# A change to a kernel

A Trainium2 kernel in raw Bass. Each change is traced through the code before it is run; then its result is given, and at the end why.

## The inputs

From the reference program:

~~~python
D_MODEL = 1024
BATCH = 1
SEQ = 512
DEPTH = 1
PLE_DIM = 256
HEAD_DIM = 64
A_Q_HEADS = 8
A_KV_HEADS = 2
A_GROUP = A_Q_HEADS // A_KV_HEADS
A_WINDOW = 128
B_HEADS = 8
B_PATTERNS = ((128, 1), (512, 4), (2048, 16))
N_HEADS_TOTAL = A_Q_HEADS + B_HEADS
A_Q = A_Q_HEADS * HEAD_DIM
A_KV = A_KV_HEADS * HEAD_DIM
B_W = B_HEADS * HEAD_DIM
D_IN = A_Q + 2 * A_KV + 3 * B_W
D_MIX = A_Q + B_W
D_FF = 2816
NUM_BUCKETS = 32
MAX_DISTANCE = 2048
BLOCK = 128
EPS = 1e-6
NEG_INF = -1e30
DEPTH_2 = 2
CTX_LEN = 256
GRID_W = 64
FOURIER_WIDTH = D_MODEL // 4
N_FOURIER_HEADS = 4
FOURIER_HEAD_DIM = FOURIER_WIDTH // N_FOURIER_HEADS
V_HEAD_DIM = 64
QK_NOPE_DIM = 64
QK_ROPE_DIM = 32
QK_HEAD_DIM = QK_NOPE_DIM + QK_ROPE_DIM
N_MLA_HEADS = (D_MODEL - FOURIER_WIDTH) // V_HEAD_DIM
MLA_WIDTH = N_MLA_HEADS * V_HEAD_DIM
Q_LORA_RANK = 384
KV_LORA_RANK = 128
MIX_WIDTH = FOURIER_WIDTH + MLA_WIDTH
IN_PROJ_WIDTH = FOURIER_WIDTH + Q_LORA_RANK + KV_LORA_RANK + QK_ROPE_DIM
def setup_inputs(seed=0):
    out = dict(first_inputs(seed))
    for name, value in second_inputs(seed + 1).items():
        if name != "x":
            out[name + "_2"] = value
    return out
def setup_inputs(seed=0):
    import zlib
    import numpy as np
    out = dict(_drawn_inputs(seed))
    spreads = {}
    factors = {'sinks': 8.0,
     'ffn2_pre_g': 2.878,
     'ffn2_post_g': 4.119,
     'ple_pre_g': 5.462,
     'ctx_2': 7.904,
     'c_ctx_2': 2.847,
     'b_ada_2': 3.662,
     'g_mix_2': 8.0,
     'b_fourier_2': 8.0,
     'g_q_a_2': 8.0,
     'w_q_b_2': 3.04,
     'g_kv_a_2': 8.0,
     'g_ffn_2': 8.0,
     'b_dw_2': 8.0,
     'g_final_2': 2.829}
    for name, (base, spread) in spreads.items():
        noise = np.random.default_rng([zlib.crc32(name.encode()), seed]).standard_normal(out[name].shape)
        drawn = base * np.exp(spread * noise) if base else spread * noise
        out[name] = __import__('jax').numpy.asarray(drawn.astype(out[name].dtype))
    for name, factor in factors.items():
        out[name] = (out[name] * factor).astype(out[name].dtype)
    return out
~~~

## The kernel

This version passes the check below. Parts that the changes do not touch are left out, as marked.

~~~python
from contextlib import ExitStack
import math
import numpy as np
import concourse.bass as bass
from concourse import mybir
F32 = mybir.dt.float32
F32R = mybir.dt.float32r
ALU = mybir.AluOpType
ACT = mybir.ActivationFunctionType
AX_X = mybir.AxisListType.X
P = 128
D = 1024
KD = D // P
TL, TC = 512, 256
DFF = 2816
KF = DFF // P
SLAB = 8 * P
RAW = 2
HL = 4
BODY = 4
HD = 64
N_BUCKETS = 32
NTAB = 640
NEG = -1e30
EPS = 1e-6
MLA_H, NOPE, ROPE = 12, 64, 32
MLA_SCALE = (NOPE + ROPE) ** -0.5
NMOD = 48
def bucket_tables():
# ... lines 30 to 32 left out
    half = N_BUCKETS // 2
# ... lines 34 to 65 left out
class Cols:
    def __init__(self):
        self.at, self.n = {}, 0
    def add(self, name, tiles):
        self.at[name] = self.n
        self.n += tiles
# ... lines 72 to 80 left out
class Role:
    def __init__(self, sem, primed=0):
        self.sem, self.n, self.primed = sem, primed, primed
    def span(self, units):
        s = Span(self.sem, self.n)
        self.n += units
        return s
class Span:
    def __init__(self, sem, base):
        self.sem, self.base = sem, base
# ... lines 91 to 100 stand in the diff
        fn(k % body, k // body)
def build(nc, d):
    ctx = ExitStack()
    with ctx:
# ... lines 105 to 107 left out
        def sb(name, shape, dt=F32, at=None):
            size = int(np.prod(shape[1:])) * 4
            if at is None:
                at = place["next"]
                place["next"] += (size + 31) // 32 * 32
                assert place["next"] <= top, name
            return nc.alloc_sbuf_tensor_at(name, shape, dt, offset=at)
        KB = 1024
# ... lines 116 to 134 left out
        XN = place["next"]
        xnh = sb("xnh", [P, KD, TL], F32R)
        xnl = sb("xnl", [P, KD, TL], F32R)
        HM = place["next"]
        hmh = sb("hmh", [P, KF, TL], F32R)
        hml = sb("hml", [P, KF, TL], F32R)
        SH = place["next"]
        sil = sb("sil", [P, TL])
# ... lines 143 to 153 stand in the diff
        f_hm = sb("f_hm", [P, KD, TL], at=HM + 72 * KB)
        nt2 = {k: sb("nt2_" + k, s, at=HM + o * KB) for k, s, o in
               (("sq", [P, 1, TL], 68), ("rstd", [P, TL], 70), ("tmp", [P, 1, TL], 86))}
        silu_c = sb("silu_c", [P, 2, D], at=CX)
# ... lines 158 to 161 left out
        tab = sb("tab", [P, 4, NTAB // 2], at=HM + 108 * KB)
# ... lines 163 to 171 left out
        sg = sb("sg", [P, KD, TL], at=HM)
        p_raw = sb("p_raw", [P, 2, TL], at=HM + 36 * KB)
        ph = sb("ph", [P, 2, TL], F32R, at=HM + 40 * KB)
        pl = sb("pl", [P, 2, TL], F32R, at=HM + 44 * KB)
# ... lines 176 to 194 left out
        yout = sb("yout", [P, KD, TL], at=XN)
        ps = ctx.enter_context(nc.psum_tensor("ps", [P, 8, TL], F32))
# ... lines 197 to 211 left out
        for name, primed in (
# ... lines 213 to 215 left out
                ("x", 0), ("xp", 0), ("cx", 4), ("fsb", 0), ("sq", 0), ("acc", 0), ("ss", 0), ("std", 0), ("rstd", 0),
                ("tmp", 0), ("xn_hi", 0), ("xn", 0), ("upd", 0), ("ev_a", 4), ("ev_d", 4),
                ("qst", 0), ("S", 0), ("mx", 0), ("negm", 0), ("exp", 0), ("rinv", 0),
                ("PT", 0), ("cp_a", 0), ("cp_d", 0), ("pv", 0), ("o", 0),
# ... lines 220 to 226 stand in the diff
            count[kind] += n
            return b
        def col(name, n=0):
            return cols[:, bass.ds(COLS.at[name] + n, 1)]
        hi_done, lo_done, used = r["slab_hi"].span(0), r["slab_lo"].span(0), r["slab_used"].span(0)
        def load(e, s0, i):
            e.wait_ge(*lo_done.on(s0 + BODY * i - RAW))
            e.dma_start(raw[:, s0 % RAW, :], d["ws"][bass.ds(s0 + BODY * i, 1)].rearrange("a p n -> (a p) n")) \
                .then_inc(raw_full[s0 % RAW], 16)
        def split_hi(e, s0, i=0):
            if isinstance(i, int) and s0 + BODY * i >= count["slabs"]:
                return
            e.wait_ge(raw_full[s0 % RAW], 16 * (s0 // RAW + 1) + 16 * (BODY // RAW) * i)
            e.wait_ge(*used.on(s0 + BODY * i - HL))
            e.activation(whi[:, s0 % HL, :], raw[:, s0 % RAW, :], ACT.Copy).then_inc(hi_done.sem, 1)
        def split_lo(e, s0, i=0):
            if isinstance(i, int) and s0 + BODY * i >= count["slabs"]:
                return
            e.wait_ge(*hi_done.on(s0 + BODY * i))
            e.tensor_tensor(wlo[:, s0 % HL, :], raw[:, s0 % RAW, :], whi[:, s0 % HL, :].bitcast(F32),
                            ALU.subtract).then_inc(lo_done.sem, 1)
        def slab(s0):
            return whi[:, s0 % HL, :], wlo[:, s0 % HL, :]
        def ring_act(e, base, n, evac=lambda j, i: None):
            def step(j, i):
                e.wait_ge(*used.on(base + BODY * i + j))
                evac(j, i)
                split_hi(e, base + j + HL, i)
            units(e, n, BODY, step)
        def ring_dve(e, base, n, evac=lambda j, i: None):
            def step(j, i):
                e.wait_ge(*used.on(base + BODY * i + j))
                evac(j, i)
                split_lo(e, base + j + HL, i)
            units(e, n, BODY, step)
        def ring_pe(e, base, n, mms):
            def step(j, i):
                e.wait_ge(*lo_done.on(base + BODY * i + j))
                mms(j, i, *slab(base + j)).then_inc(used.sem, 1)
            units(e, n, BODY, step)
        def mm3(e, out, a, b, start, stop):
            e.matmul(out, a[0], b[0], start=start, stop=False, skip_group_check=True)
            e.matmul(out, a[0], b[1], start=False, stop=False, skip_group_check=True)
            return e.matmul(out, a[1], b[0], start=False, stop=stop, skip_group_check=True)
        def blk(pair, b, n=P):
            return tuple(w[:, b * n:(b + 1) * n] for w in pair)
        def dense(e, out, w, acts, T, kb=KD, wait_k=None):
            for k in range(kb):
                if wait_k is not None:
                    wait_k(k)
# ... lines 277 to 282 stand in the diff
            LOADS = 6
            def __init__(self):
                self.const = r["const"].span(4)
                self.negs = r["negs"].span(1)
                self.silu = r["silu_c"].span(1)
                self.first = None
                self.mm, self.relx = r["tab_mm"].span(1), r["relx"].span(1)
                self.tsb = r["tab_sb"].span(1)
            def wait(self, e):
                e.wait_ge(s_setup, 16 * self.LOADS)
            def pool(self, e):
# ... lines 294 to 301 left out
                self.wait(e)
                e.tensor_copy(relx[:].rearrange("b (h r) -> b h r", r=16),
                              rel[:].unsqueeze(2).broadcast_to([N_BUCKETS + 1, 16, 16])).then_inc(self.relx.sem, 1)
            def act(self, e):
                for c in range(2):
                    load_x(e, c)
                for dst, src in ((cols[:], d["cols"]), (onehot[:], d["onehot"]), (rel[0:N_BUCKETS, :], d["rel_bias"]),
                                 (ident[:], d["ident"]), (negs[:, 0:8], d["sinks"].partition_broadcast(P)),
                                 (negs[:, 8:16], d["no_sinks"].partition_broadcast(P))):
# ... lines 311 to 327 stand in the diff
                m, a, b = ((0, 0, 3), (0, 3, 6), (0, 6, 8), (1, 0, 3), (1, 3, 6), (1, 6, 8))[part]
                src = tab[:, 2 * m:2 * m + 2, :].rearrange("p c x -> p (c x)").unsqueeze(1)
                dst = d["tables"][m].rearrange("h (r i) x -> (h r) i x", r=16)
                e.dma_start(dst[:, a:b, :], src.broadcast_to([P, b - a, NTAB])).then_inc(s_tab, 16)
            def pe(self, e):
                e.wait_ge(*self.const.on(3))
            def pe_rest(self, e):
                self.wait(e)
                e.wait_ge(*self.relx.on(0))
                for m in range(2):
                    for c in range(2):
                        mm = e.matmul(ps[:, 2 * m + c, 0:320], relx[:, P * m:P * m + P],
                                      onehot[:, m, c * 320:(c + 1) * 320], start=True, stop=True)
# ... lines 341 to 362 stand in the diff
                for n in range(first, self.n if last is None else last):
                    self.ready(e, n)
                    if n >= 4:
                        e.wait_ge(*self.ss.on(n - 4))
                    e.activation(self.t["sq"][:, n % 4, 0:self.T], self.srcs[n], ACT.Square).then_inc(self.sq.sem, 1)
            def pe_stats(self, e, first=0, last=None):
                for n in range(first, self.n if last is None else last):
                    e.wait_ge(*self.sq.on(n))
                    e.matmul(ps[:, self.bank, 0:self.T], ones[:], self.t["sq"][:, n % 4, 0:self.T], start=n == 0,
                             stop=n == self.n - 1, skip_group_check=True).then_inc(self.ss.sem, 1)
            def act_std(self, e, half=False):
                e.wait_ge(*self.ss.on(self.n - 1))
                f = 4.0 if half else 1.0
                e.activation(self.t["rstd"][:, 0:self.T], ps[:, self.bank, 0:self.T], ACT.Sqrt,
                             scale=f / self.dim, bias=eps[:, int(half):int(half) + 1]).then_inc(self.std.sem, 1)
# ... lines 378 to 383 stand in the diff
                    e.activation(self.outs[0][:, n, 0:self.T], self.t["tmp"][:, n % 2, 0:self.T], ACT.Identity,
                                 bias=self.shift(n)).then_inc(self.hi.sem, 1)
            def dve_tiles(self, e):
                e.wait_ge(*self.rs.on(0))
                def lo(n):
                    e.wait_ge(*self.hi.on(n))
                    e.scalar_tensor_tensor(out=self.outs[1][:, n, 0:self.T], in0=self.t["tmp"][:, n % 2, 0:self.T],
                                           scalar=self.shift(n), in1=self.outs[0][:, n, 0:self.T].bitcast(F32),
                                           op0=ALU.add, op1=ALU.subtract).then_inc(self.out.sem, 1)
# ... lines 393 to 395 left out
                    e.scalar_tensor_tensor(out=self.t["tmp"][:, n % 2, 0:self.T], in0=self.srcs[n],
                                           scalar=self.gain(n), in1=self.t["rstd"][:, 0:self.T],
                                           op0=ALU.mult, op1=ALU.mult).then_inc(self.tmp.sem, 1)
# ... lines 399 to 407 left out
        class Modulation:
            def __init__(self, l):
                self.l, self.first = l, take("ada", NMOD)
                self.prod, self.prod_d = r["prod"].span(NMOD), r["prod_d"].span(NMOD)
                self.acc = r["mod_acc"].span(2 * NMOD)
                self.mod, self.gain = r["mod"].span(1), r["gain"].span(4)
# ... lines 414 to 428 left out
            def finish(self, e):
                e.wait_ge(*self.acc.on(2 * NMOD - 1))
                l, c = self.l, COLS.at[f"b_ada{self.l}"]
                e.tensor_tensor(mod[:, l], mod[:, l], cols[:, c:c + NMOD].unsqueeze(2).broadcast_to([P, NMOD, 2]),
                                ALU.add).then_inc(self.mod.sem, 1)
                e.wait_ge(*self.mod.on(0))
                for st in range(2):
                    for w, (g0, g) in enumerate(((8, "g_mix"), (32, "g_ffn"))):
                        c = COLS.at[f"{g}{l}"]
                        e.scalar_tensor_tensor(out=gains[:, l, st, w, :], in0=mod[:, l, g0:g0 + KD, st], scalar=1.0,
                                               in1=cols[:, c:c + KD], op0=ALU.add, op1=ALU.mult) \
                            .then_inc(self.gain.sem, 1)
        class Tiles:
            def __init__(self, units_):
                self.units = units_
            def on(self, n):
# ... lines 445 to 524 stand in the diff
                if conv is not None:
                    self.yg, self.yv = r["yg"].span(KF), r["yv"].span(KF)
                    self.cg, self.cv = r["cg"].span(2 * KF), r["cv"].span(2 * KF)
            def pe(self, e):
                T, acts = self.T, (xnh, xnl)
# ... lines 530 to 538 stand in the diff
                def hid(m, q):
                    e.wait_ge(*self.h.on(m))
                    e.activation(hmh[:, bass.ds(m, 1), 0:T].rearrange("p a t -> p (a t)"), hbuf[:, q, 0:T],
                                 ACT.Copy).then_inc(self.h_hi.sem, 1)
                def evac(j, i):
                    q, m = j // 2, 2 * i + j // 2
# ... lines 545 to 551 stand in the diff
                        return
                    l = self.conv
                    y, ro, off = (yg, self.yg, 0) if j % 2 == 0 else (yv, self.yv, KF)
# ... lines 555 to 557 left out
                    if j % 2 == 1:
                        e.wait_ge(*self.cg.on(2 * m + 1))
                        e.wait_ge(*self.h.on(m - 1))
                        e.activation(sil[:, 0:T], yg[:, q, 0:T], ACT.Silu, bias=col(f"b_dw{l}", m)) \
                            .then_inc(self.sil.sem, 1)
                        split_hi(e, self.base + j + HL, i)
                        hid(m, q)
                def step(j, i):
                    e.wait_ge(*used.on(self.base + BODY * i + j))
# ... lines 567 to 569 left out
                    if self.mods is not None:
                        self.mods.act(e, BODY * i + j, j % 2)
                units(e, 2 * KF, BODY, step)
            def pool(self, e):
                if self.mods is not None:
# ... lines 575 to 587 stand in the diff
                    dst = (slice(None), bass.ds(m, 1), slice(0, T))
                    e.tensor_tensor(hml[dst].rearrange("p a t -> p (a t)"), hbuf[:, q, 0:T],
                                    hmh[dst].rearrange("p a t -> p (a t)").bitcast(F32),
                                    ALU.subtract).then_inc(self.h_lo.sem, 1)
                def conv(j, m, q):
# ... lines 593 to 595 left out
                    for k, (o, s, w) in enumerate(((slice(1, T), slice(0, T - 1), f"w_dw0{l}"),
# ... lines 597 to 599 left out
                        e.scalar_tensor_tensor(out=y[:, q, o], in0=ps[:, j, s], scalar=col(w, m + off), in1=y[:, q, o],
                                               op0=ALU.mult, op1=ALU.add).then_inc(dn.sem, 1)
                def step(j, i):
                    q, m = j // 2, 2 * i + j // 2
                    e.wait_ge(*used.on(self.base + BODY * i + j))
                    if self.conv is not None:
# ... lines 606 to 612 stand in the diff
                        else:
                            e.wait_ge(*self.cv.on(2 * m + 1))
                            make_h(m, q, yv[:, q, 0:T])
# ... lines 616 to 624 stand in the diff
            SH = KF // 2
            def __init__(self, T, gu, stream=None, gate=None, x_role=None):
                self.T, self.gu, self.gate = T, gu, gate
# ... lines 628 to 641 left out
            def bank(self, n):
# ... lines 643 to 687 left out
            def update(self, e, hf):
                xs, T = self.stream
# ... lines 690 to 692 left out
            def dve(self, e):
                def step(hf, b, j, i, k):
# ... lines 695 to 703 left out
                    if self.guest is not None and hf == 1 and isinstance(k, int) and k == 2:
                        self.guest.dve_rstd(e)
                        self.guest.dve_tiles(e)
                self.halves(e, step)
# ... lines 708 to 716 stand in the diff
                        e.wait_ge(*down.fsb.on(n))
# ... lines 718 to 724 stand in the diff
                self.down.pe(e)
                self.post.pe(e)
# ... lines 727 to 739 left out
        class Attention:
            def __init__(self, heads, tt, tiles, q, k, v, qst, p, pt, mix, dk, scale, ready, q0=0, kslot=None,
# ... lines 742 to 878 left out
            def __init__(self, mix, n, tt, outs, ready):
                self.mix, self.n, self.tt = mix, n, tt
                self.outs, self.ready = outs, ready
                self.mm, self.hi, self.out = r["mt_mm"].span(n), r["mt_hi"].span(n), r["mt"].span(n)
# ... lines 883 to 901 left out
        class Mixer1:
            EARLY, N, H, STEPS = 5, len(IN1), 16, 18
            BANKS = ((7,), (5,), (2,), (7,), (5,), (2,), (5,), (7,), (2, 5), (2, 5), (7, 5), (7, 5), (7,), (5,), (7,), (7,),
# ... lines 905 to 1161 left out
            def combine(self, e, h):
# ... lines 1163 to 1165 left out
                for u, qt, bank_done in self.order(h):
                    first, n = self.keys(h, qt)
                    at, g0 = self.p_at(h, qt), (3 - qt + first) * P
                    e.wait_ge(*self.S.on(bank_done))
                    e.tensor_tensor_reduce(out=sp[h % 2][:, at:at + n], in0=self.s_ap(h, qt), in1=strip[h % 2][:, g0:g0 + n],
                                           scale=-0.125, scalar=negs[:, h:h + 1], op0=ALU.add, op1=ALU.min,
# ... lines 1172 to 1226 left out
        class OutProj:
            guest = None
            def __init__(self, T, acts, ready, stream=None, gate=None, x_role=None):
                self.T, self.acts, self.ready, self.stream, self.gate = T, acts, ready, stream, gate
                self.base = take("slabs", KD)
                self.out = r["ev_a"].span(KD) if gate is None else r[x_role].span(KD)
            def pe(self, e):
                self.ready(e)
                def mms(j, i, hi, lo):
                    k = BODY * i + j
                    e.wait_ge(*self.out.on(k - 4))
                    return dense(e, ps[:, j, 0:self.T], (hi, lo), self.acts, self.T)
# ... lines 1239 to 1243 left out
            def act(self, e):
# ... lines 1245 to 1251 left out
                def evac(j, i):
                    n = BODY * i + j
                    e.activation(f_hm[:, bass.ds(n, 1), :].rearrange("p a t -> p (a t)"), ps[:, j, :],
                                 ACT.Identity, bias=col("b_out", n)).then_inc(self.out.sem, 1)
                ring_act(e, self.base, KD, evac)
            def dve(self, e):
                if self.gate is None:
                    return ring_dve(e, self.base, KD)
                xs, T = self.stream
                def evac(j, i):
                    n = BODY * i + j
                    xa = xs[:, bass.ds(n, 1), 0:T].rearrange("p a t -> p (a t)")
                    e.scalar_tensor_tensor(out=xa, in0=ps[:, j, 0:T], scalar=self.gate(n), in1=xa, op0=ALU.mult,
                                           op1=ALU.add).then_inc(self.out.sem, 1)
                ring_dve(e, self.base, KD, evac)
# ... lines 1267 to 1289 stand in the diff
                            mm = mm3(e, ps[:, n, :], blk(slab(self.base + KD + s), 2 * n + k), (ph[:, k, :], pl[:, k, :]),
                                     k == 0, k == 1)
                        mm.then_inc(self.e.sem if n < 3 else used.sem, 1)
            def act(self, e):
                e.wait_ge(*self.mods.gain.on(3))
# ... lines 1295 to 1320 stand in the diff
        class LatentIn:
            def __init__(self, T, xn, key0, rotate, full):
                self.T, self.tt, self.xn, self.key0, self.rotate, self.full = T, T // P, xn, key0, rotate, full
# ... lines 1324 to 1329 left out
            def cq_ready(self, e, c):
                e.wait_ge(*self.cq.on(c if self.full else 0))
            def pe(self, e):
                T, acts = self.T, (xnh, xnl)
# ... lines 1334 to 1389 left out
        class Fourier:
            def __init__(self, l, T, inp, nq, nkv):
# ... lines 1392 to 1474 left out
            def __init__(self, norm):
                self.norm = norm
# ... lines 1477 to 1486 left out
            def __init__(self, T, norm, rotate, four):
                self.T, self.norm, self.rotate, self.four = T, norm, rotate, four
                self.base = take("slabs", MLA_H // 2)
                self.a = r["ev_a"].span(MLA_H)
                self.v = r["q_add"].span(MLA_H if rotate else 0)
                self.rot = r["rot"].span(2 * MLA_H if rotate else 0)
# ... lines 1493 to 1531 left out
            def __init__(self, T, norm, key0, after=None):
                self.T, self.tt, self.norm, self.key0, self.after = T, T // P, norm, key0, after
                self.base = take("slabs", 2)
                n = MLA_H // 2 + self.tt
                self.vt = r["vt"].span(self.tt)
                self.a, self.v = r["ev_a"].span(n), r["ev_d"].span(n)
# ... lines 1538 to 1605 left out
        class Final:
            def __init__(self, ready):
                self.norm = Norm([x[:, n, :] for n in range(KD)], ready, TL, D, nt, lambda n: col("g_final", n),
                                 plain=yout)
# ... lines 1610 to 1621 left out
        class Keys:
            def __init__(self, l, x_ready, host):
# ... lines 1624 to 1646 left out
        class Mixer:
            def __init__(self, l, st, x_ready, std_free=lambda e: None, host=None):
                T, xs, key0 = ((TL, x, 0), (TC, cx, TL))[st]
# ... lines 1650 to 1652 left out
                zero = lambda n: col("zero", n)
# ... lines 1654 to 1665 left out
                def ready(e):
                    q_ready(e)
                    e.wait_ge(*kv.a.on(MLA_H // 2 + kv.tt - 1))
                    e.wait_ge(*kv.v.on(MLA_H // 2 + kv.tt - 1))
                    e.wait_ge(s_krope, 16 * spread)
# ... lines 1671 to 1678 left out
                acts = [(xnh[:, k, 0:T], xnl[:, k, 0:T]) for k in range(2)] + \
# ... lines 1680 to 1711 left out
        class LatentFfn:
            def __init__(self, l, st, x_done, host=None, whole=False):
# ... lines 1714 to 1720 stand in the diff
                self.gu.pe(e)
                self.down.pe(e)
# ... lines 1723 to 1730 left out
        setup = Setup()
        tables_view = d["tables"]
        strips_view = [bass.AP(tables_view.tensor, P * NTAB * h + P - 1, [[NTAB - 1, P], [1, TL]]) for h in range(16)]
        after = lambda sp: (lambda e, n: e.wait_ge(*sp.on(n)))
        ffn1 = Ffn(0, "ffn1_pre_g", "ffn1_post_g", lambda e, n: e.wait_ge(x_full[n // 2], 16), None)
        first_pre = ffn1.pre
        setup.first = first_pre.norm
        pre1 = PreNorm((x, TL), after(ffn1.post.out), lambda n: col("attn_pre_g", n), lambda n: col("zero", n), ffn1.post)
        mix1 = Mixer1(pre1.out)
        outp = OutProj(TL, [(q1[:, 2 * c, :], q1[:, 2 * c + 1, :]) for c in range(KD)],
# ... lines 1741 to 1749 stand in the diff
        c_ffn = LatentFfn(0, 1, c_mix.out.out, host=x_mix0.out)
        x_ffn0 = LatentFfn(0, 0, x_mix0.out.out, host=c_ffn.down, whole=True)
        c_kv = Keys(1, after(c_ffn.down.out), host=x_ffn0.down)
        x_mix1 = Mixer(1, 0, after(x_ffn0.down.out), host=c_kv.kv)
        x_ffn1 = LatentFfn(1, 0, x_mix1.out.out)
        last = Final(after(x_ffn1.down.out))
# ... lines 1756 to 1867 left out
    T = (TL, TC)[st]
# ... lines 1869 to 1956 left out
~~~

## The check

Each version is built for the chip and then run in the instruction-level simulator with its race detector on. The run must end, and the outputs must be finite and agree with the reference within bounds. A version can fail by a data race, a semaphore race, a deadlock, NaN or inf, wrong values, a read of memory that it has not written, or a refusal by the build. The simulator fills memory that was never written with NaN and refuses most reads of bytes that still belong to an earlier tile. The race detector takes semaphore waits and drains, with what follows from them, as order. Queue order serves between TensorE's matmuls and transposes, except in the row-tile case below; on another engine it does not order a compute instruction's write after an earlier compute instruction's read, whatever the distance. It also counts as data races, when nothing orders them, two engines on one PSUM bank and 32-partition quadrant, reads included; two matmuls from different row tiles of one tiling mode into one bank and quadrant; and two Pool instructions in which different Q7 cores both read or both write the same 16 partitions, the cores being counted from each operand's start partition. A wait on an engine's compute instruction covers its earlier compute instructions. Most reads of SBUF or PSUM bytes last written under another tensor's name are refused, padding included.

## Change 1, to the kernel above

~~~diff
--- before.py
+++ after.py
@@ -91,10 +91,12 @@
     def on(self, k):
         v = self.base + k + 1
         return self.sem, max(v, 0) if isinstance(v, int) else v
-def units(e, n, body, fn):
+def units(e, n, body, fn, peel=0):
+    for k in range(peel * body):
+        fn(k % body, k // body)
     full = n // body if n // body >= 2 else 0
     if full:
-        with e.Fori(0, full) as i:
+        with e.Fori(peel, full) as i:
             for j in range(body):
                 fn(j, i)
     for k in range(full * body, n):
@@ -143,11 +145,15 @@
         hbuf = sb("hbuf", [P, 2, TL])
         RP = place["next"]
         rope = sb("rope", [P, TL])
+        r2 = sb("r2", [P, TL], at=HM + 98 * KB)
+        gate = sb("gate", [P, TL], at=HM + 100 * KB)
+        up = sb("up", [P, TL], at=HM + 102 * KB)
         yg = sb("yg", [P, 2, TL], at=AR)
         yv = sb("yv", [P, 2, TL], at=AR + 4 * KB)
         rstd = sb("rstd", [P, TL], at=SH)
         tmp = sb("tmp", [P, 2, TL], at=SH + 2 * KB)
         nt = dict(sq=sb("nt_sq", [P, 4, TL], at=HM + 60 * KB), rstd=rstd, tmp=tmp)
+        nt_r2 = dict(nt, rstd=r2)
         fsb = sb("fsb", [P, 4, TL], at=XN)
         pn_ffn = dict(sq=sb("pf_sq", [P, 4, TL], at=XN + 8 * KB), rstd=rstd, tmp=tmp)
         pn_hm = dict(sq=sb("ph_sq", [P, 4, TL], at=HM + 48 * KB), rstd=rstd, tmp=tmp)
@@ -220,7 +226,7 @@
                 ("in_hi", 0), ("va_hi", 0), ("va_lo", 0), ("in_lo", 0), ("vz", 0), ("negs", 0), ("cmb", 0), ("snk", 0), ("scl", 0), ("pt_hi", 0), ("pt_lo", 0), ("o_hi", 0),
                 ("mt_mm", 0), ("mt_hi", 0), ("mt", 0), ("fin_hi", 0), ("fin", 0), ("pq_hi", 0), ("pq", 0),
                 ("f_mm", 0), ("f_hi", 0), ("f", 0), ("four_hi", 0), ("four", 0), ("cq", 0), ("kr", 0),
-                ("rot", 0), ("q_add", 0), ("vt", 0), ("p_hi", 0), ("p_lo", 0), ("e", 0), ("sg", 4), ("y", 0), ("yout", 0)):
+                ("rot", 0), ("q_add", 0), ("vt", 0), ("p_hi", 0), ("p_lo", 0), ("e", 0), ("sg", 4), ("gs", 4), ("us", 0), ("y", 0), ("yout", 0)):
             r[name] = Role(sem(name), primed)
         def take(kind, n):
             b = count[kind]
@@ -277,6 +283,14 @@
                 act = acts[k] if isinstance(acts, list) else tuple(a[:, k, 0:T] for a in acts)
                 mm = mm3(e, out, blk(w, k), act, k == 0, k == kb - 1)
             return mm
+        def dense_and_sums(e, out, w, pre):
+            norm = pre.norm
+            for at, k in enumerate(norm.order):
+                e.wait_ge(*norm.out.on(at))
+                mm = mm3(e, out, blk(w, k), (xnh[:, k, :], xnl[:, k, :]), at == 0, at == KD - 1)
+                if at < KD - 1:
+                    norm.pe_stats(e, at, at + 1)
+            return mm
         def load_x(e, c):
             e.dma_start(x[:, 2 * c:2 * c + 2, :], d["xT"][:, 2 * c:2 * c + 2, :]).then_inc(x_full[c], 16)
         class Setup:
@@ -311,17 +325,18 @@
                     e.dma_start(dst, src).then_inc(s_setup, 16)
                 e.dma_start(silu_c[:], d["c"].partition_broadcast(P)).then_inc(s_cload, 16)
                 e.wait_ge(*self.const.on(3))
-                self.first.act_squares(e)
+                self.wait(e)
                 for s in range(RAW):
+                    self.first.act_scaled(e, 4 * s, 4 * s + 4)
                     split_hi(e, s)
+                    if s == 0:
+                        e.wait_ge(*self.mm.on(0))
+                        e.activation(tab[:], ps[:, 0:4, 0:NTAB // 2], ACT.Copy, scale=8.0).then_inc(self.tsb.sem, 1)
             def act_rest(self, e):
-                self.wait(e)
-                e.wait_ge(*self.mm.on(0))
-                e.activation(tab[:], ps[:, 0:4, 0:NTAB // 2], ACT.Copy, scale=8.0).then_inc(self.tsb.sem, 1)
                 e.wait_ge(*self.tsb.on(0))
-                self.first.act_hi(e)
                 for s in range(RAW, HL):
                     split_hi(e, s)
+            def act_conditioning(self, e):
                 e.wait_ge(s_cload, 16)
                 e.activation(silu_c[:], silu_c[:], ACT.Silu).then_inc(self.silu.sem, 1)
             def act_store(self, e, part):
@@ -341,22 +356,27 @@
                 mm.then_inc(self.mm.sem, 1)
                 e.wait_ge(*self.tsb.on(0))
             def dve(self, e):
+                self.wait(e)
                 for s in range(RAW):
+                    for n in range(4 * s, 4 * s + 4):
+                        self.first.dve_scaled(e, n)
                     split_lo(e, s)
             def dve_rest(self, e):
                 for s in range(RAW, HL):
                     split_lo(e, s)
                 e.tensor_scalar(negs[:], negs[:], -1.0, None, ALU.mult).then_inc(self.negs.sem, 1)
         class Norm:
-            def __init__(self, srcs, ready, T, dim, t, gain=None, shift=None, outs=None, plain=None, bank=4):
-                self.bank = bank
+            def __init__(self, srcs, ready, T, dim, t, gain=None, shift=None, outs=None, plain=None, bank=4, order=None):
+                self.bank, self.order = bank, order or range(len(srcs))
                 self.srcs, self.ready, self.T, self.dim, self.t = srcs, ready, T, dim, t
                 self.gain, self.shift, self.outs, self.plain = gain, shift, outs, plain
                 n = self.n = len(srcs)
                 self.sq, self.ss = r["sq"].span(n), r["ss"].span(n)
                 self.std, self.rs = r["std"].span(1), r["rstd"].span(1)
                 if outs is not None:
-                    self.tmp, self.hi, self.out = r["tmp"].span(n), r["xn_hi"].span(n), r["xn"].span(n)
+                    self.hi, self.out = r["xn_hi"].span(n), r["xn"].span(n)
+                    if t is not nt_r2:
+                        self.tmp = r["tmp"].span(n)
                 if plain is not None:
                     self.out = r["yout"].span(n)
             def act_squares(self, e, first=0, last=None):
@@ -378,6 +398,20 @@
             def dve_rstd(self, e):
                 e.wait_ge(*self.std.on(0))
                 e.reciprocal(self.t["rstd"][:, 0:self.T], self.t["rstd"][:, 0:self.T]).then_inc(self.rs.sem, 1)
+            def act_scaled(self, e, first=0, last=None):
+                for at in range(first, self.n if last is None else last):
+                    n = self.order[at]
+                    self.ready(e, n)
+                    e.activation(self.outs[0][:, n, :], self.srcs[n], ACT.Copy, scale=self.gain(n)).then_inc(self.hi.sem, 1)
+                    if at >= 4:
+                        e.wait_ge(*self.ss.on(at - 4))
+                    e.activation(self.t["sq"][:, at % 4, :], self.srcs[n], ACT.Square).then_inc(self.sq.sem, 1)
+            def dve_scaled(self, e, at):
+                n = self.order[at]
+                e.wait_ge(*self.hi.on(at))
+                e.scalar_tensor_tensor(out=self.outs[1][:, n, :], in0=self.srcs[n], scalar=self.gain(n),
+                                       in1=self.outs[0][:, n, :].bitcast(F32), op0=ALU.mult,
+                                       op1=ALU.subtract).then_inc(self.out.sem, 1)
             def act_hi(self, e):
                 for n in range(self.n):
                     e.wait_ge(*self.tmp.on(n))
@@ -445,80 +479,94 @@
                 sp, k = self.units[n]
                 return sp.on(k)
         class PreNorm:
-            def __init__(self, stream, ready, gain, shift, post=None, std_free=lambda e: None, host=None, whole=False):
+            def __init__(self, stream, ready, gain, shift, post=None, std_free=lambda e: None, host=None, whole=False,
+                         late=False):
                 xs, T = stream
-                self.norm = Norm([xs[:, n, 0:T] for n in range(KD)], ready, T, D, pn_ffn if whole else nt, gain, shift,
-                                 (xnh, xnl))
+                self.late = late
+                self.norm = Norm([xs[:, n, 0:T] for n in range(KD)], ready, T, D,
+                                 nt_r2 if late else pn_ffn if whole else nt, gain, shift, (xnh, xnl),
+                                 order=post.order if late and post else None)
                 self.out, self.std_free = self.norm.out, std_free
                 self.stats, self.tiles = host is None, not whole
+                if late and post is not None:
+                    post.next = self.norm
                 if host is not None:
                     self.host, host.guest = host, self.norm
             def act(self, e):
                 if self is first_pre:
+                    setup.act_rest(e)
                     self.norm.act_std(e)
-                elif self.stats:
+                    return setup.act_conditioning(e)
+                if self.late:
+                    self.norm.act_scaled(e)
+                    return self.norm.act_std(e)
+                if self.stats:
                     self.norm.act_squares(e)
                     self.std_free(e)
                     self.norm.act_std(e)
-                if self is first_pre:
-                    setup.act_rest(e)
-                elif self.tiles:
+                if self.tiles:
                     self.norm.act_hi(e)
             def pe(self, e):
+                if self is first_pre:
+                    setup.pe_rest(e)
+                if self.late:
+                    return
                 if self.stats:
                     self.norm.pe_stats(e)
-                if self is first_pre:
-                    setup.pe_rest(e)
                 if not self.tiles:
                     e.wait_ge(*self.host.out.on(KD - 1))
             def dve(self, e):
+                if self is first_pre:
+                    setup.dve_rest(e)
                 if self.stats:
                     self.norm.dve_rstd(e)
-                if self is first_pre:
-                    setup.wait(e)
-                if self.tiles:
+                if self.tiles and not self.late:
                     self.norm.dve_tiles(e)
-                if self is first_pre:
-                    setup.dve_rest(e)
         class PostNorm:
-            POOL = (1, 3, 5)
-            def __init__(self, srcs, ready, t, gain, half, early=0):
+            def __init__(self, srcs, ready, t, gain, half, early=0, order=tuple(range(KD))):
                 self.norm = Norm(srcs, ready, TL, D, t, gain)
-                self.half, self.early, self.gain = half, early, gain
+                self.half, self.early, self.gain, self.order, self.next = half, early, gain, order, None
+                self.POOL = (order[1], order[3], order[5])
                 self.upd = r["upd"].span(KD)
                 on_dve, on_pool = r["x"].span(KD - len(self.POOL)), r["xp"].span(len(self.POOL))
-                dve_tiles = [n for n in range(KD) if n not in self.POOL]
+                dve_tiles = [n for n in order if n not in self.POOL]
                 self.out = Tiles([(on_pool, self.POOL.index(n)) if n in self.POOL else (on_dve, dve_tiles.index(n))
                                   for n in range(KD)])
             def act(self, e):
                 self.norm.act_squares(e, self.early)
                 self.norm.act_std(e, self.half)
             def add(self, e, n):
-                e.wait_ge(*self.upd.on(n))
-                e.tensor_tensor(x[:, n, :], x[:, n, :], self.norm.t["tmp"][:, n % 2, :], ALU.add) \
+                at = self.order.index(n)
+                e.wait_ge(*self.upd.on(at))
+                e.tensor_tensor(x[:, n, :], x[:, n, :], self.norm.t["tmp"][:, at % 2, :], ALU.add) \
                     .then_inc(self.out.units[n][0].sem, 1)
             def pe(self, e):
                 self.norm.pe_stats(e)
             def pool(self, e):
                 for n in self.POOL:
-                    if n > 1:
-                        e.wait_ge(*self.out.on(n - 2))
                     self.add(e, n)
             def dve(self, e):
                 m = self.norm
                 m.dve_rstd(e)
                 e.wait_ge(*m.rs.on(0))
-                for n in range(KD):
-                    if n >= 2:
-                        e.wait_ge(*self.out.on(n - 2))
-                    e.scalar_tensor_tensor(out=m.t["tmp"][:, n % 2, :], in0=m.srcs[n], scalar=self.gain(n),
+                for at, n in enumerate(self.order):
+                    if at >= 2:
+                        e.wait_ge(*self.out.on(self.order[at - 2]))
+                    e.scalar_tensor_tensor(out=m.t["tmp"][:, at % 2, :], in0=m.srcs[n], scalar=self.gain(n),
                                            in1=m.t["rstd"][:], op0=ALU.mult, op1=ALU.mult).then_inc(self.upd.sem, 1)
-                    if n >= 1 and n - 1 not in self.POOL:
-                        self.add(e, n - 1)
-                self.add(e, KD - 1)
+                    if at >= 1 and self.order[at - 1] not in self.POOL:
+                        self.add(e, self.order[at - 1])
+                    if at >= 2 and self.next is not None:
+                        self.next.dve_scaled(e, at - 2)
+                self.add(e, self.order[KD - 1])
+                if self.next is not None:
+                    self.next.dve_scaled(e, KD - 2)
+                    self.next.dve_scaled(e, KD - 1)
         class GateUp:
-            def __init__(self, T, xn, conv=None, mods=None):
-                self.T, self.xn, self.conv, self.mods = T, xn, conv, mods
+            def __init__(self, T, pre, conv=None, mods=None):
+                self.T, self.pre, self.xn, self.conv, self.mods = T, pre, pre.out, conv, mods
+                if pre.late:
+                    self.gs, self.us = r["gs"].span(KF), r["us"].span(KF)
                 self.base = take("slabs", 2 * KF)
                 self.sil, self.h = r["sil"].span(KF), r["h"].span(KF)
                 self.h_hi, self.h_lo = r["h_hi"].span(KF), r["h_lo"].span(KF)
@@ -530,9 +578,21 @@
                 def mms(j, i, hi, lo):
                     if j % 2 == 0:
                         e.wait_ge(*self.h.on(2 * i + j // 2 - 2))
+                    if self.pre.late:
+                        if j == 0 and isinstance(i, int):
+                            return dense_and_sums(e, ps[:, j, :], (hi, lo), self.pre)
+                        mm = dense(e, ps[:, j, :], (hi, lo), acts, T)
+                        return mm
                     mm = dense(e, ps[:, j, 0:T], (hi, lo), acts, T,
                                wait_k=(lambda k: e.wait_ge(*self.xn.on(k))) if j == 0 else None)
                     return mm
+                if self.pre.late:
+                    def first(j, i):
+                        e.wait_ge(*lo_done.on(self.base + BODY * i + j))
+                        mms(j, i, *slab(self.base + j)).then_inc(used.sem, 1)
+                        if j == 0 and isinstance(i, int):
+                            self.pre.norm.pe_stats(e, KD - 1)
+                    return units(e, 2 * KF, BODY, first, 1)
                 ring_pe(e, self.base, 2 * KF, mms)
             def act(self, e):
                 T = self.T
@@ -545,7 +605,8 @@
                     if self.conv is None:
                         if j % 2 == 0:
                             e.wait_ge(*self.h.on(m - 1))
-                            e.activation(sil[:, 0:T], ps[:, j, 0:T], ACT.Silu).then_inc(self.sil.sem, 1)
+                            e.wait_ge(*self.gs.on(m))
+                            e.activation(sil[:, 0:T], gate[:], ACT.Silu).then_inc(self.sil.sem, 1)
                         else:
                             split_hi(e, self.base + j + HL, i)
                             hid(m, q)
@@ -575,13 +636,13 @@
                     self.mods.pool(e)
             def dve(self, e):
                 T = self.T
-                def make_h(m, q, up):
+                def make_h(m, q, val):
                     e.wait_ge(*self.sil.on(m))
                     e.wait_ge(*self.h_lo.on(m - 2))
                     if self.conv is None:
-                        e.tensor_tensor(hbuf[:, q, 0:T], sil[:, 0:T], up, ALU.mult).then_inc(self.h.sem, 1)
+                        e.tensor_tensor(hbuf[:, q, 0:T], sil[:, 0:T], val, ALU.mult).then_inc(self.h.sem, 1)
                     else:
-                        e.scalar_tensor_tensor(out=hbuf[:, q, 0:T], in0=up, scalar=col(f"b_dw{self.conv}", m + KF),
+                        e.scalar_tensor_tensor(out=hbuf[:, q, 0:T], in0=val, scalar=col(f"b_dw{self.conv}", m + KF),
                                                in1=sil[:, 0:T], op0=ALU.add, op1=ALU.mult).then_inc(self.h.sem, 1)
                 def lo(m, q):
                     e.wait_ge(*self.h_hi.on(m))
@@ -606,7 +667,9 @@
                         conv(j, m, q)
                     if j % 2 == 1:
                         if self.conv is None:
-                            make_h(m, q, ps[:, j, 0:T])
+                            e.tensor_tensor(up[:], ps[:, j, :], r2[:], ALU.mult).then_inc(self.us.sem, 1)
+                            e.wait_ge(*self.us.on(m))
+                            make_h(m, q, up[:])
                             if self.mods is not None:
                                 self.mods.dve(e, BODY * i + j, j % 2)
                             split_lo(e, self.base + j + HL, i)
@@ -616,9 +679,14 @@
                             split_lo(e, self.base + j + HL, i)
                         lo(m, q)
                     else:
+                        if self.conv is None:
+                            e.wait_ge(*self.sil.on(m - 1))
+                            e.tensor_tensor(gate[:], ps[:, j, :], r2[:], ALU.mult).then_inc(self.gs.sem, 1)
                         if self.mods is not None:
                             self.mods.dve(e, BODY * i + j, j % 2)
                         split_lo(e, self.base + j + HL, i)
+                if self.pre.late:
+                    e.wait_ge(*self.pre.norm.rs.on(0))
                 units(e, 2 * KF, BODY, step)
         class Down:
             guest = None
@@ -708,9 +776,9 @@
                 if self.gate is not None:
                     self.update(e, 1)
         class Ffn:
-            def __init__(self, l, pre_gain, post_gain, ready, post):
-                self.pre = PreNorm((x, TL), ready, lambda n: col(pre_gain, n), lambda n: col("zero", n), post)
-                gu = self.gu = GateUp(TL, self.pre.out, mods=Modulation(l))
+            def __init__(self, l, pre_gain, post_gain, ready, post, order=tuple(range(KD))):
+                self.pre = PreNorm((x, TL), ready, lambda n: col(pre_gain, n), lambda n: col("zero", n), post, late=True)
+                gu = self.gu = GateUp(TL, self.pre, mods=Modulation(l))
                 down = self.down = Down(TL, gu)
                 def f_ready(e, n):
                     if n < 4:
@@ -718,7 +786,7 @@
                     else:
                         e.wait_ge(*used.on(down.base + 2 * Down.SH - 1))
                 srcs = [fsb[:, n, :] if n < 4 else ps[:, n - 4, :] for n in range(KD)]
-                self.post = down.post = PostNorm(srcs, f_ready, pn_ffn, lambda n: col(post_gain, n), True, 4)
+                self.post = down.post = PostNorm(srcs, f_ready, pn_ffn, lambda n: col(post_gain, n), True, 4, order)
             def pe(self, e):
                 self.pre.pe(e)
                 self.gu.pe(e)
@@ -1267,23 +1335,28 @@
                 if self.guest is not None:
                     self.guest.dve_rstd(e)
         class Embed:
-            def __init__(self, xn, mods):
-                self.xn, self.mods = xn, mods
+            def __init__(self, pre, mods):
+                self.pre, self.mods = pre, mods
+                self.gs = r["gs"].span(KD)
                 self.base = take("slabs", 10)
                 self.e = r["e"].span(6)
                 self.sg, self.y = r["sg"].span(KD), r["y"].span(KD)
                 self.p_hi, self.p_lo = r["p_hi"].span(1), r["p_lo"].span(1)
             def pe(self, e):
-                def mms(j, i, hi, lo):
-                    e.wait_ge(*self.sg.on(BODY * i + j - 4))
-                    return dense(e, ps[:, j, :], (hi, lo), (xnh, xnl), TL,
-                                 wait_k=(lambda k: e.wait_ge(*self.xn.on(k))) if j == 0 else None)
-                ring_pe(e, self.base, KD, mms)
+                for n in range(KD):
+                    e.wait_ge(*lo_done.on(self.base + n))
+                    if n >= 4:
+                        e.wait_ge(*self.gs.on(n - 4))
+                    if n == 0:
+                        dense_and_sums(e, ps[:, 0, :], slab(self.base), self.pre).then_inc(used.sem, 1)
+                        self.pre.norm.pe_stats(e, KD - 1)
+                    else:
+                        dense(e, ps[:, n % 4, :], slab(self.base + n), (xnh, xnl), TL).then_inc(used.sem, 1)
                 e.wait_ge(*self.p_lo.on(0))
                 for s in range(2):
                     e.wait_ge(*lo_done.on(self.base + KD + s))
                     for n in range(4):
-                        e.wait_ge(*self.sg.on(4 + n))
+                        e.wait_ge(*self.gs.on(4 + n))
                         if s:
                             e.wait_ge(*self.y.on(n))
                         for k in range(2):
@@ -1295,26 +1368,31 @@
                 for dst, src in ((cx, d["ctxT"]), (rope, d["rope"])):
                     e.dma_start(dst[:], src).then_inc(s_block2, 16)
                 e.dma_start(p_raw[:], d["pT"]).then_inc(s_pload, 16)
-                def gate(j, i):
-                    n = BODY * i + j
-                    e.activation(sg[:, n, :], ps[:, j, :], ACT.Sigmoid).then_inc(self.sg.sem, 1)
-                for h in range(2):
-                    ring_act(e, self.base + 4 * h, 4, lambda j, i: gate(j, h))
-                    if h == 0:
+                for n in range(KD):
+                    e.wait_ge(*self.gs.on(n))
+                    e.activation(sg[:, n, :], sg[:, n, :], ACT.Sigmoid).then_inc(self.sg.sem, 1)
+                    split_hi(e, self.base + n + HL)
+                    if n == 3:
                         e.wait_ge(s_pload, 16)
                         e.activation(ph[:], p_raw[:], ACT.Copy).then_inc(self.p_hi.sem, 1)
                 ring_act(e, self.base + KD, 2)
             def dve(self, e):
-                ring_dve(e, self.base, 4)
-                e.wait_ge(*self.p_hi.on(0))
-                e.tensor_tensor(pl[:], p_raw[:], ph[:].bitcast(F32), ALU.subtract).then_inc(self.p_lo.sem, 1)
-                ring_dve(e, self.base + 4, 4)
+                e.wait_ge(*self.pre.norm.rs.on(0))
+                for n in range(KD):
+                    e.wait_ge(*used.on(self.base + n))
+                    e.tensor_tensor(sg[:, n, :], ps[:, n % 4, :], r2[:], ALU.mult).then_inc(self.gs.sem, 1)
+                    split_lo(e, self.base + n + HL)
+                    if n == 3:
+                        e.wait_ge(*self.p_hi.on(0))
+                        e.tensor_tensor(pl[:], p_raw[:], ph[:].bitcast(F32), ALU.subtract).then_inc(self.p_lo.sem, 1)
                 for s in range(2):
                     for n in range(4):
                         if n < 3:
                             e.wait_ge(*self.e.on(3 * s + n))
                         else:
                             e.wait_ge(*used.on(self.base + KD + s))
+                        if s == 0:
+                            e.wait_ge(*self.sg.on(4 * s + n))
                         e.tensor_tensor(f_hm[:, 4 * s + n, :], sg[:, 4 * s + n, :], ps[:, n, :], ALU.mult) \
                             .then_inc(self.y.sem, 1)
                     split_lo(e, self.base + KD + s + HL)
@@ -1714,7 +1792,7 @@
                 T, xs = ((TL, x), (TC, cx))[st]
                 self.pre = PreNorm((xs, T), lambda e, n: e.wait_ge(*x_done.on(n)), lambda n: gains[:, l, st, 1, n:n + 1],
                                    lambda n: mod[:, l, 24 + n, st:st + 1], None, lambda e: None, host, whole)
-                self.gu = GateUp(T, self.pre.out, conv=l)
+                self.gu = GateUp(T, self.pre, conv=l)
                 self.down = Down(T, self.gu, (xs, T), lambda n: mod[:, l, 40 + n, st:st + 1], ("x", "cx")[st])
             def pe(self, e):
                 self.pre.pe(e)
@@ -1741,9 +1819,9 @@
                        lambda e: e.wait_ge(*mix1.o.on(KD - 1)))
         f_tiles = [f_hm[:, n, :] for n in range(KD)]
         post1 = PostNorm(f_tiles, after(outp.out), pn_hm, lambda n: col("attn_post_g", n), False)
-        ffn2 = Ffn(1, "ffn2_pre_g", "ffn2_post_g", after(post1.out), post1)
-        pre2 = PreNorm((x, TL), after(ffn2.post.out), lambda n: col("ple_pre_g", n), lambda n: col("zero", n), ffn2.post)
-        emb = Embed(pre2.out, ffn2.gu.mods)
+        ffn2 = Ffn(1, "ffn2_pre_g", "ffn2_post_g", after(post1.out), post1, (4, 5, 6, 7, 0, 1, 2, 3))
+        pre2 = PreNorm((x, TL), after(ffn2.post.out), lambda n: col("ple_pre_g", n), lambda n: col("zero", n), ffn2.post, late=True)
+        emb = Embed(pre2, ffn2.gu.mods)
         post2 = PostNorm(f_tiles, after(emb.y), pn_hm, lambda n: col("ple_post_g", n), False)
         c_mix = Mixer(0, 1, lambda e, n: e.wait_ge(s_block2, 32), lambda e: e.wait_ge(*post2.out.on(KD - 1)))
         x_mix0 = Mixer(0, 0, after(post2.out), host=c_mix.out)
~~~

### Trace

1. Hunks in order.
   - `units` gains `peel`.
   - `r2`, `gate`, `up` (2 KB each) at HM+98/100/102 KB, and `nt_r2`.
   - Roles `gs` (primed 4) and `us`.
   - `dense_and_sums`: interleaves one output bank with bank 4.
   - `Setup.act`/`dve`: scaled tiles mixed with slab splits; tab copy moved; Silu of `silu_c` split off.
   - `Norm`: `order`, no `tmp` span for `nt_r2`, `act_scaled`, `dve_scaled`.
   - `PreNorm`: `late`. `PostNorm`: `order`, `next`, Pool wait removed.
   - `GateUp`: peeled PE loop, gate and up multiplied by r2 on VectorE.
   - `Ffn`, `Embed` (`gs`, in-place sigmoid in `sg`), `LatentFfn`, constructors.

2. `units` with n=44, body=4, peel=1: the plain trips give i=0, j=0..3, then `Fori(1, 11)` covers slabs 4..43, and full*body=44 leaves no tail. Each slab appears once. ScalarE and VectorE keep peel 0 and the same counts.

3. Places. hmh takes HM+0..44 and hml 44..88 KB; sil is 88..90, hbuf 90..94, rope 94..96. The new buffers take 98..104 and tab starts at 108. No printed buffer with a known address falls in 98..104. Several placements, AR among them, are left out, so aliasing with those cannot be settled here. `nt_sq` at 60..68 covers hml tiles 8..11; those are written many slabs after the statistics, behind `used` waits.

4. Does setup deadlock? ScalarE: tiles 0..3 to xnh and squares, `split_hi(0)`, wait `mm`, tab copy, then tile 4, whose square waits ss(0). PE: `pe_rest` waits `tsb`, supplied before tile 4; the first slab then needs lo_done(0) and out(0). VectorE gives out 0..3 and `split_lo(0)` before needing hi(4), which is issued ahead of the ss(0) wait. PE does k=0, sum 0, and so on; ss(3) needs out(3), present. Then `act_rest` splits 2 and 3, and `act_std` waits ss(7), supplied by `pe_stats(e, KD - 1)`. VectorE splits 2 and 3 before `dve_rstd`. No cycle.

5. Are gain columns and constants loaded? `self.wait(e)` now precedes the scaled tiles on both engines, and ScalarE has waited `const.on(3)`. x tiles come through `ready`, and VectorE follows via `hi`. The tab matmuls use banks 0..3; `pe_rest` waits `tsb` before slab 0 enters bank 0. xnh is now written before `mm`; the addresses of onehot and relx are left out, so no overlap is shown.

6. The scaled copy: `ACT.Copy, scale=self.gain(n)` with a [P,1] operand. The Trainium skill ("ScalarE: Activation LUTs") lets scale be an immediate or a per-partition pointer. Id 128 or 129 has its own operand handling, and the skill does not say that it forbids a pointer scale. xnl is x·g minus xnh, so the pair represents x·g. r2 depends only on the token, the free index, and multiplies the product afterwards: the same value as before. The shift dropped is `zero` for all three late norms.

7. `dense_and_sums` opens two groups, in banks 0 and 4. PSUM zero regions are per bank, so start in bank 4 leaves bank 0 alone. sq slot at%4 is reused after ss(at-4).

8. PostNorm counts. With order (4,5,6,7,0,1,2,3), POOL=(5,7,1) and VectorE tiles (4,6,0,2,3). VectorE adds 4 at at=1, 6 at at=3, 0 at at=5, 2 at at=7, then 3: this matches `dve_tiles`. Pool's removed wait: Pool's tile at at=3 waits upd(3), and VectorE issued upd(3) only after waiting out(order[1]), so order remains. The tmp slots are protected by `if at >= 2`.

9. Is fsb overwritten while needed? xnh[n] shares bytes with fsb[n] for n<4 and with pf_sq for n=4..7. For pre2 ScalarE writes xnh[4] first; the post norm's `act_std` waited its last ss, so pf_sq is dead. xnh[0] at at=4 waits out of tile 0, which follows the VectorE read of fsb[0]. This is what the rotated order is for. pre1 is not late, so ffn1.post.next stays None and its natural order is harmless.

10. PSUM at the seam to Embed: VectorE reads ps bank 0 (tile 4) at at=0. PE enters bank 0 only after out(0), issued at at=2. Banks 1..3 follow out(7). Bank 4: sum 0 waits sq(0), which comes after the post norm's `act_std` on ScalarE. Clean.

11. Cycle check of next: `dve_scaled(at-2)` needs hi(at-2), which needs out(order[at-2]), already added at at-1 by VectorE or by Pool from upd(at-2). hi(5) waits behind ss(0), which needs out(0) and lo_done(base), whose split was made four slabs ahead. hi(7) needs ss(2). No cycle. ffn2 after post1 uses natural order, with sources in f_hm, which xnh does not touch.

12. GateUp, m=0, middle m=10, last m=21. VectorE writes gate after sil(m-1); ScalarE reads it after gs(m) and h(m-1). With m=0, on(-1) equals the span's base and is met. The up buffer: the write at m+1 must follow the make_h read at m. `lo(m)` waits h_hi(m), which ScalarE issued after h(m), so that read is complete. `us.on(m)` covers the read after write. PE's h(m-2) covers both VectorE bank reads; ScalarE no longer reads these banks. ScalarE at j even now waits gs(m), whose producer waits only used and sil(m-1): no loop.

13. hbuf over tmp, and sil over rstd: the sil write waits gs(0), after all post-norm VectorE work. The hbuf write follows hi(7), which waited the last add. r2 rewritten for ffn2 and pre2 comes after every earlier reader through h or x.

14. Embed. VectorE writes sg[n], ScalarE applies sigmoid after gs(n). PE's wait changed from sg to gs, enough for banks. Does the s=1 multiply read sg[4..7] before the sigmoid, having no `sg` wait? VectorE at n=7 ran `split_lo(base+11)`, waiting hi_done(base+11), which ScalarE issued after sigmoid 7. A wait covers ScalarE's earlier compute instructions, so all eight are ordered. For s=1 banks, PE waits y(n) as before. ph at 40..44, pl at 44..48 and sg at 0..16 KB are disjoint.

15. `gs` primed 4: the priming lines are left out. Every printed wait counts through Span, whose base should include it as for `sg`. Nothing printed shows a mismatch.

16. No fault was found. The riskiest access is the write of xnh over fsb and pf_sq, closed by `self.ready(e, n)` with the rotated order; next is the unguarded sg[4..7] read, closed by the hi_done wait in `split_lo`. What remains is unseen aliasing at HM+98 KB or under xnh in setup, and the pointer scale on Copy. The forecast is a pass.

Verdict before the run: it passes the check (chance of passing: 79 in 100).

### Result

The version passed the check. It also gave the right result on a Trainium2 chip.

## Why change 1 passed

A near version deadlocked:

~~~text
DeadlockException: Deadlock detected!
simulate(): machine quiescent with 20 timeline(s) still parked — deadlock:
  core 0 I-10557: parked on SemWait { wait: SyncWait { sync_type: semaphore, id: 144, ant_name: Some("ss"), wait_mode: sem_ge_imm, wait_value: Some(1), wait_reg: None }, receive_overhead_ns: 8 }
  core 0 I-14069: parked on SemWait { wait: SyncWait { sync_type: semaphore, id: 148, ant_name: Some("xn_hi"), wait_mode: sem_ge_imm, wait_value: Some(6), wait_reg: None }, receive_overhead_ns: 7 }
[cut]
~~~

From that version to this one:

~~~diff
--- before.py
+++ after.py
@@ -330,7 +330,8 @@
                     self.first.act_scaled(e, 4 * s, 4 * s + 4)
                     split_hi(e, s)
+                    if s == 0:
+                        e.wait_ge(*self.mm.on(0))
+                        e.activation(tab[:], ps[:, 0:4, 0:NTAB // 2], ACT.Copy, scale=8.0).then_inc(self.tsb.sem, 1)
             def act_rest(self, e):
-                e.wait_ge(*self.mm.on(0))
-                e.activation(tab[:], ps[:, 0:4, 0:NTAB // 2], ACT.Copy, scale=8.0).then_inc(self.tsb.sem, 1)
                 e.wait_ge(*self.tsb.on(0))
                 for s in range(RAW, HL):
@@ -374,5 +375,7 @@
                 self.std, self.rs = r["std"].span(1), r["rstd"].span(1)
                 if outs is not None:
-                    self.tmp, self.hi, self.out = r["tmp"].span(n), r["xn_hi"].span(n), r["xn"].span(n)
+                    self.hi, self.out = r["xn_hi"].span(n), r["xn"].span(n)
+                    if t is not nt_r2:
+                        self.tmp = r["tmp"].span(n)
                 if plain is not None:
                     self.out = r["yout"].span(n)
~~~

The easiest break is the startup loop between ScalarE and PE, with VectorE stalled behind it. `act_scaled(e, 4, 8)` waits `ss.on(0)` before the square of tile 4. PE issues that sum only after `setup.pe_rest`, which ends in `e.wait_ge(*self.tsb.on(0))`. Only ScalarE's tab copy increments `tsb`, so the copy must precede tile 4. The lines under `if s == 0:` place it there, and `mm` needs nothing from tile 4.

The near version kept the copy in `act_rest`, after both batches: ScalarE waits for PE, PE waits for ScalarE. Its message fits. I-10557 waits `ss` at 1, likely the square of tile 4. I-14069 waits `xn_hi` at 6, likely VectorE's `dve_scaled` for position 5: ScalarE had issued five scaled copies and stopped. The rule comes from the code: each engine's stream is in order and no wait may depend on its own later instruction.

The second hunk stops a later stall. Late norms never increment `tmp`, yet the near version reserved 8 units for each. `pre1` would wait for 9 with only its own 8 increments possible. That stall is not run; the first came earlier.

The trace in hindsight. The forecast was right. Step 4 decided it: it walked `mm`, the tab copy, `tsb`, the sum and tile 4 in the issued order, which is the cycle the near version closed. One reason in it is false: step 9, repeated in step 16, says that the rotated order protects `fsb`. In natural order `xnh[0]` would also wait for the add of tile 0, which follows the read of `fsb[0]`. The rotation serves PSUM: tiles 4..7 are read from banks 0..3, and PE enters bank 0 after the first `dve_scaled`, issued at position 2. In natural order that is before VectorE has read tile 4 from bank 0. Step 10 checked this seam correctly for the rotated order. There is also a gap: step 1 lists "no `tmp` span for `nt_r2`", but no later step tests it, and the three late norms would otherwise leave 24 `tmp` units never incremented. Steps 3, 5 and 15 rested on left-out lines (addresses, priming), and step 6 left the pointer scale on Copy open. The build, simulator pass and correct chip result settle the pointer scale, and show no harm from those placements or the priming.

To carry over. When startup work on one engine is split or moved around a wait on another engine's sums, follow what that engine must receive first. When a norm stops incrementing a role, check that it also stops reserving units in that role's span.
